# A change to a kernel

A Trainium2 kernel in raw Bass. Each change is traced through the code before it is run; then its result is given, and at the end why.

## The inputs

From the reference program:

~~~python
D_MODEL = 1024
BATCH = 1
SEQ = 512
DEPTH = 1
CHUNK = 64
N_PREV_CHUNKS = 8
BAND = (N_PREV_CHUNKS + 1) * CHUNK
HEAD_DIM = 64
H_A = 8
H_B = 4
V_DIM_B = 2 * HEAD_DIM
W_A = H_A * HEAD_DIM
QK_B = H_B * 2 * HEAD_DIM
W_B = H_B * V_DIM_B
REL_CLIP = 128
N_REL = 2 * REL_CLIP + 1
ROT_DIM = HEAD_DIM // 4
ROPE_THETA = 500000.0
D_FF = 4 * D_MODEL
Q_BLOCK = 128
LN_EPS = 1e-5
RMS_EPS = 1e-5
NEG_INF = -1e30
DEEPNORM_ALPHA = (2.0 * DEPTH) ** 0.25
DEEPNORM_BETA = (8.0 * DEPTH) ** -0.25
N_GATES = 2
IN_COLS = 3 * W_A + 2 * QK_B + W_B + N_GATES * D_MODEL
GDN_HEADS = 4
GDN_HEAD_DIM = 128
GDN_WIDTH = GDN_HEADS * GDN_HEAD_DIM
GDN_CONV = 4
GDN_CHUNK = 64
DIL_HEADS = 8
DIL_HEAD_DIM = 64
DIL_WIDTH = DIL_HEADS * DIL_HEAD_DIM
DIL_PATTERNS = ((128, 1), (512, 4), (2048, 16))
BAND_BLOCK = 128
MIX_WIDTH = GDN_WIDTH + DIL_WIDTH
IN_COLS_2 = 3 * GDN_WIDTH + GDN_WIDTH + 2 * GDN_HEADS + 3 * DIL_WIDTH
D_FF_2 = 2816
FFN_CONV = 3
EPS = 1e-6
_drawn_inputs = setup_inputs
def setup_inputs(seed=0):
    out = dict(first_inputs(seed))
    for name, value in second_inputs(seed + 1).items():
        if name != "x":
            out[name + "_2"] = value
    return out
def setup_inputs(seed=0):
    import zlib
    import numpy as np
    out = dict(_drawn_inputs(seed))
    spreads = {}
    factors = {'b_gate': 5.35,
     'rel_bias': 2.824,
     'lambda_q1': 64.0,
     'lambda_q2': 3.346,
     'lambda_k2': 5.142,
     'subln_g': 3.553,
     'norm1_w_2': 3.73,
     'gdn_norm_w_2': 6.157,
     'norm2_w_2': 10.81,
     'final_norm_w_2': 8.017}
    for name, (base, spread) in spreads.items():
        noise = np.random.default_rng([zlib.crc32(name.encode()), seed]).standard_normal(out[name].shape)
        drawn = base * np.exp(spread * noise) if base else spread * noise
        out[name] = __import__('jax').numpy.asarray(drawn.astype(out[name].dtype))
    for name, factor in factors.items():
        out[name] = (out[name] * factor).astype(out[name].dtype)
    return out
~~~

## The kernel

This version passes the check below. Parts that the changes do not touch are left out, as marked.

~~~python
import math
from contextlib import ExitStack
import numpy as np
import concourse.bass as bass
from concourse import mybir
F32 = mybir.dt.float32
F32R = mybir.dt.float32r
I32 = mybir.dt.int32
ALU = mybir.AluOpType
ACT = mybir.ActivationFunctionType
AX = mybir.AxisListType
S = 512
D = 1024
ALPHA = 2.0 ** 0.25
# ... lines 15 to 53 left out
    mult = ((dist >= 0) & (dist <= 128)).astype(np.float64)
# ... lines 55 to 61 left out
PANELS = [("w_in", i) for u in range(4) for i in (u, 4 + u, 8 + u)]
# ... lines 63 to 66 left out
def ff_order(total, group, ahead):
    seq, done, groups = [], 0, -(-total // group)
# ... lines 69 to 88 left out
PANELS += [("w_o_2", i) for i in range(8)]
for _kind, _i in FF2:
    if _kind == "up":
        PANELS += [("w_up", _i), ("w_up", 22 + _i)]
# ... lines 93 to 98 stand in the diff
LOW_AT = 3
def steps_of(name):
    return {"w_down_end": 6}.get(name, 8)
# ... lines 102 to 105 left out
STEPS_DECAYS = (2, 3, 3)
STEPS_INVERSE = (4, 4, 4)
# ... lines 108 to 114 stand in the diff
        while later:
            later.pop(0)()
    def run(gens, n):
        while n > 0 and gens:
# ... lines 119 to 123 left out
    def load_weights():
        do("load", st["loads"])
        st["loads"] += 1
    def ready_weights(upto):
# ... lines 128 to 139 stand in the diff
        ready_weights(n + HL)
        if st["lows"] <= n:
            low_weights()
        st["taken"] += 1
        return n
    def project(name, i, steps=0, flush_at=3, then=None, between=()):
        n = take(name, i)
        many = steps_of(name)
        do("panel", n)
        for p, k in enumerate(k_order(name)):
            do("mm", n, k)
            if p == many - 1:
# ... lines 152 to 157 stand in the diff
                if q == p:
                    do(*item)
            if p < many - 1:
                run(side, steps * (p + 1) // many - steps * p // many)
        if then is not None:
# ... lines 163 to 168 stand in the diff
            do("panel", n)
        many = steps_of(names[0][0])
# ... lines 171 to 260 left out
    first = [take("w_in", i) for i in (0, 4, 8)]
# ... lines 262 to 317 left out
        for half in (range(4), range(4, 8)):
# ... lines 319 to 328 left out
    def residual(name, tag, sums):
        first = project_first([(name, i) for i in range(BEGUN)], 4)
# ... lines 331 to 334 left out
    def layer_norm(norm, high, low):
# ... lines 336 to 348 left out
        for i in range(8):
# ... lines 350 to 362 left out
            if i == 4:
                ready_weights(st["taken"] + HL)
                low_weights()
# ... lines 366 to 381 stand in the diff
    layer_norm(1, "splitx2", "lowx2")
    do("ring", "P", (0, 1, 2, 4))
    do("ring", "O", (6,))
# ... lines 385 to 527 left out
    first = project_first([("w_o_2", i) for i in range(BEGUN)], 0, (
# ... lines 529 to 546 left out
    for kind, i in FF2:
# ... lines 548 to 559 left out
        else:
            if started:
                taps3()
            if i == 2:
                flush()
                first = project_first([("w_down_end", m) for m in range(BEGUN)])
# ... lines 566 to 602 left out
def at(*item):
    return RANK[item]
# ... lines 605 to 647 left out
for _shared, _kinds in SHARED.items():
    _count = 0
    for _item in WORK:
# ... lines 651 to 657 stand in the diff
           "scan1": "C", "scan2": "C", "scano": "Q", "scan2odd": "Q", "gated": "T", "sums2": "S", "rowcopy": "X", "idle": "S"}
SECOND = {"decay2": ("kk", "kq"), "scan2": ("scan2odd",)}
PAIRED = ("inv0", "inva", "invb", "solve", "solvek")
def place_banks():
    rings, bank, before, holds = {"X": (5,), "Q": (7,), "U": (7,)}, {}, {}, {}
    turn = dict.fromkeys("PSTOXQUCDI", 0)
    def place(item):
        ring = RING_OF[item[0]]
        b = rings[ring][turn[ring] % len(rings[ring])]
        turn[ring] += 1
        bank[item] = b
        before[item] = holds.get(b)
# ... lines 670 to 721 left out
GATE_HOMES = (41, 42, 43, 44, 45, 46, 47, 32, 33, 34, 35, 20, 21, 37, 38, 39)
STRIP_B, COS, SIN, ANG, TURN = 36, 37, 38, 39, 40
# ... lines 724 to 729 stand in the diff
DEC, EG, LT, AT, GT = 32, 8, 24, 20, 32
STATE, UU, STRIP_D = 8, 10, 48
# ... lines 732 to 738 stand in the diff
for _name, _n in (("soft", 96), ("freq", 2), ("lam", 8), ("lt", 128), ("sub", 1), ("half", 16), ("warm", 1), ("ss", 32),
                  ("ln", 32), ("rms", 16), ("cw", 48), ("rn", 32), ("ba", 32), ("bet", 16), ("al", 16), ("e1", 16),
# ... lines 741 to 748 left out
    def wait_ge(self, sem, value):
        if value > self.seen.get(sem.name, 0):
            self.e.wait_ge(sem, value)
            self.seen[sem.name] = value
# ... lines 753 to 759 left out
def build(nc, a, out):
    ctx = ExitStack()
# ... lines 762 to 767 stand in the diff
            pass
        Xf = sb("Xf", [128, 12, 512])
        Wraw = sb("Wraw", [128, RAW, 1024])
        Whi = sb("Whi", [128, HL, 1024], F32R)
        Wlo = sb("Wlo", [128, HL, 1024], F32R)
# ... lines 773 to 777 left out
        SG = Signals(nc, ctx)
# ... lines 779 to 783 left out
        def F(i):
            return Fm[:, i, :] if i < XF else Xf[:, i - XF, :]
        def R(i):
# ... lines 787 to 792 stand in the diff
            return sm[:, SM[name] + first:SM[name] + first + n]
# ... lines 794 to 807 left out
        def half(r):
# ... lines 809 to 817 left out
        XT, XN = slice(0, 256), slice(256, 512)
# ... lines 819 to 840 left out
        def features(name, i, k):
# ... lines 842 to 845 left out
            if name == "w_o_2":
                return R(gated_home(k)), R(gated_home(k) + 1)
            if name == "w_o":
# ... lines 849 to 856 stand in the diff
            return tuple(R(j) for j in HID2[(8 * g + k) % 9])
        def parts_of(name, i, k):
# ... lines 859 to 864 left out
            if name == "w_o":
# ... lines 866 to 874 stand in the diff
                if k < 4:
# ... lines 876 to 879 left out
            j = (8 * (i // 8) if name == "w_down" else 16) + k
            return (SG["hid2_hi"], at("gated2", j)), (SG["hid2_lo"], at("gated2", j))
        def high_part(n, k):
# ... lines 883 to 888 stand in the diff
                for kind in ("plain", "ropein", "gate"):
# ... lines 890 to 893 left out
            if name == "w_o":
# ... lines 895 to 902 stand in the diff
                if i < 16:
# ... lines 904 to 906 left out
                return SG["mixed2"], at("mixed2", n)
# ... lines 908 to 914 stand in the diff
            if j >= 6:
                w.wait_ge(SG["out_p"], j - 5)
            else:
                w.wait_ge(SG["out_v"], j + 1)
# ... lines 919 to 924 stand in the diff
                if PANELS[i[0]][0] == "w_down_end":
                    return [(SG["down2_b"], at("down2b", *i))]
                return [(SG["merge_b"], at("merge", PANELS[i[0]][1]))]
# ... lines 928 to 1018 left out
        def summed(tag, j):
# ... lines 1020 to 1026 stand in the diff
                return SG["mixed2"], at("mixed2", NTH["w_o_2", j])
            if tag == 4:
                return SG["down2"], at("down2", NTH["w_down_end", j])
# ... lines 1030 to 1056 left out
        def q_freed(w, u, j):
            if 4 <= u < 8 and j < 2:
                w.wait_ge(SG["scored"], at("score", u - 4, 7))
            if 2 <= u < 8 and j == 2:
                w.wait_ge(SG["vturned"], at("vturn", u - 2))
        def tensor_engine(e):
# ... lines 1063 to 1068 stand in the diff
                if BEFORE[item] is not None:
                    for s, v in let_go(BEFORE[item]):
                        w.wait_ge(s, v)
            for what, *i in WORK:
                if what == "mm":
                    n, k = i
                    name, j = PANELS[n]
                    w.wait_ge(SG["w_hi"], n + 1)
                    w.wait_ge(*low_part(n))
                    split = name == "w_ab" and k >= 4
# ... lines 1079 to 1082 left out
                    for part in parts_of(name, j, k):
                        w.wait_ge(*part)
                    b = bank("panelb" if split else "panel", n)
                    hi, lo = (x[:, n % HL, 128 * k:128 * k + 128] for x in (Whi, Wlo))
                    b = b[:, tokens_of(name, j)]
                    xh, xl = (x[:, tokens_of(name, j)] for x in features(name, j, k))
                    order = k_order(name)
                    first = k == order[0] or (split and k == 4)
                    last = k == order[-1]
                    mm(b, lo, xh, first, False)
                    mm(b, hi, xl, False, False)
# ... lines 1094 to 1099 stand in the diff
                        bank_free("panelb", n)
                    hi, lo = (x[:, n % HL, 128 * k:128 * k + 128] for x in (Whi, Wlo))
                    xh, xl = (x[:, LATER] for x in features(*PANELS[n], k))
# ... lines 1103 to 1108 left out
                elif what == "mmhigh":
# ... lines 1110 to 1114 left out
                    high, _ = parts_of(name, j, k)
                    w.wait_ge(*high)
                    hi, lo = (x[:, n % HL, 128 * k:128 * k + 128] for x in (Whi, Wlo))
                    mm(bank("panel", n), hi, features(name, j, k)[0], k == 0, False)
                    w.wait_ge(*((SG["first_lo"], 1) if n == 0 and k < 4 else low_part(n)))
                    mm(bank("panel", n), lo, features(name, j, k)[0], False, False)
                elif what == "mmlow":
                    n, k = i
                    name, j = PANELS[n]
                    _, low = parts_of(name, j, k)
                    w.wait_ge(*low)
                    last = k == steps_of(name) - 1
                    m = mm(bank("panel", n), Whi[:, n % HL, 128 * k:128 * k + 128], features(name, j, k)[1], False, last)
                    if last:
                        m.then_inc(SG["panel"], 1)
# ... lines 1130 to 1418 left out
        def scalar_engine(e):
            w = Waits(e)
# ... lines 1421 to 1435 stand in the diff
                    e.dma_start(F(j), a["x"][128 * j:128 * j + 128, :]).then_inc(SG[f"x_landed{j}"], 16)
                elif what == "splitfirst":
                    w.wait_ge(SG["first_landed"], 16)
                    act(Whi[:, 0, 0:512], Wraw[:, 0, 0:512]).then_inc(SG["first_hi"], 1)
                elif what == "xsplit":
                    j, = i
                    w.wait_ge(SG[f"x_landed{j}"], 16)
                    act(R(2 * j), F(j)).then_inc(SG["x_hi"], 1)
                elif what == "plain":
# ... lines 1445 to 1448 left out
                    act(F(HOMES[u][j]), b, scale=0.125 if j == 0 else 1.0).then_inc(SG["plain"], 1)
                elif what == "ropein":
# ... lines 1451 to 1454 left out
                    act(F(HOMES[u][j]), b, scale=0.125 if j == 0 else 1.0).then_inc(SG["ropein"], 1)
                elif what == "vturn":
                    u, = i
                    w.wait_ge(SG["vturned"], at("vturn", u))
                    if 4 <= u < 8:
                        w.wait_ge(SG["valued"], at("value", u - 4, 3))
                    if u == 8:
                        w.wait_ge(*sig("baturned", "baturn"))
                    act(F(HOMES[u][3]), bank("vturn", u)).then_inc(SG["vt"], 1)
# ... lines 1464 to 1501 left out
                elif what == "feat":
                    u, = i
                    w.wait_ge(SG["feated"], at("feat", u))
                    act(R(16 + 2 * u).rearrange("p (r n) -> p r n", n=4), bank("feat", u).rearrange("p (n r) -> p r n", n=4),
                        scale=small("sub")).then_inc(SG["feat_hi"], 1)
# ... lines 1507 to 1518 left out
                elif what == "merge":
                    j, = i
                    w.wait_ge(SG["gates_added"], at("merge", j))
                    act(R(2 * j), F(GATE_HOMES[j])).then_inc(SG["merged_hi"], 1)
                elif what == "sum":
# ... lines 1524 to 1534 left out
                    else:
# ... lines 1536 to 1538 left out
                        cols = sum_cols(tag, j)
                        act(F(SQ + r % 3)[:, cols], sum_src(tag, j)[:, cols], ACT.Square).then_inc(SG["sq"], 1)
# ... lines 1541 to 1544 left out
                elif what == "affine":
# ... lines 1546 to 1548 left out
                    w.wait_ge(SG["y_hi" if norm == 0 else "x2_hi"], j + 1)
                    act(F(j), F(j), ACT.Identity, bias=col(b, j), scale=col(g, j)).then_inc(SG["affine"], 1)
                elif what == "splity":
# ... lines 1552 to 1567 stand in the diff
                    w.wait_ge(*sig("gains", "gains"))
                    act(R(2 * j), F(j), ACT.Identity, bias=small("gains", 8 + j), scale=small("gains", j)).then_inc(SG["x2_hi"], 1)
# ... lines 1570 to 1575 left out
                elif what == "rmsrows" and i[0] != 4:
                    t_, = i
                    of, cols = ("rowcopy", LATER) if t_ == 5 else ("rmsrows", slice(0, 512))
                    w.wait_ge(*sig(of, "rmsrows", t_))
                    act(F({2: R1, 3: R2, 5: R3}[t_])[:, cols], bank(of, t_)[:, cols]).then_inc(SG["a_norm"], 1)
                elif what == "convin":
# ... lines 1582 to 1586 left out
                    act(F(CT + j % 4), F(CU + j % 3), scale=small("cw", 4 * CONVS[j] + 3)).then_inc(SG["tap3"], 1)
# ... lines 1588 to 1684 left out
                elif what == "gated":
                    h, = i
                    if h % 2:
                        w.wait_ge(SG["gatedz"], at("gated", h))
                        for z in (h - 1, h):
                            act(R(gated_home(z)), F(Z[z])).then_inc(SG["gated_hi"], 1)
                elif what == "splitx3":
                    j, = i
                    w.wait_ge(SG["mixed2"], at("mixed2", NTH["w_o_2", j]))
                    act(R(2 * j), F(X2 + j), scale=col("n2", j)).then_inc(SG["x3_hi"], 1)
                elif what == "conv3":
# ... lines 1696 to 1701 left out
                    act(F(C3 + r % 6), F(U3 + r % 3), scale=col("fconv", 3 * m + 2)).then_inc(SG["tap2"], 1)
                elif what == "gated2":
                    j, = i
                    g = RANK["conv3", j] - 1
                    w.wait_ge(SG["taps3"], 2 * (g + 1))
# ... lines 1707 to 1713 stand in the diff
                elif what == "final":
                    m, = i
                    w.wait_ge(SG["down2"], at("down2", NTH["w_down_end", m]))
                    x = F(X2 + m)[:, tokens_of("w_down_end", m)]
                    act(x, x, scale=col("nf", m)).then_inc(SG["final"], 1)
                elif what == "finalb":
                    m, = i
                    w.wait_ge(SG["down2_b"], at("down2b", NTH["w_down_end", m]))
                    x = F(X2 + m)[:, LATER]
                    act(x, x, scale=col("nf", m)).then_inc(SG["final_b"], 1)
        def vector_engine(e):
            w = Waits(e)
            steps = [0]
            def tt(o, x, y, op):
                return e.tensor_tensor(o, x, y, op)
# ... lines 1729 to 1732 left out
            def stt(o, x, s, y, op0, op1):
                return e.scalar_tensor_tensor(out=o, in0=x, scalar=s, in1=y, op0=op0, op1=op1)
            def own(instruction):
                steps[0] += 1
# ... lines 1737 to 1748 stand in the diff
                elif what == "lowfirst":
                    w.wait_ge(SG["first_hi"], 1)
                    tt(Wlo[:, 0, 0:512], Wraw[:, 0, 0:512], Whi[:, 0, 0:512].bitcast(F32), ALU.subtract).then_inc(SG["first_lo"], 1)
                elif what == "xsplit":
                    j, = i
                    w.wait_ge(SG["x_hi"], at("xsplit", j))
                    tt(R(2 * j + 1), F(j), R(2 * j).bitcast(F32), ALU.subtract).then_inc(SG["x_lo"], 1)
# ... lines 1756 to 1817 left out
                    e.tensor_tensor_reduce(p, bank("score", u, j)[:, 0:n], strip[:, 512 - n:512], 1.0, LOW, ALU.add, ALU.max,
                                           mx).then_inc(SG["masked"], 1)
# ... lines 1820 to 1860 left out
                elif what == "feat":
                    u, = i
                    w.wait_ge(SG["feat_hi"], at("feat", u))
                    hi, lo = (x.rearrange("p (r n) -> p r n", n=4) for x in (R(16 + 2 * u), R(17 + 2 * u)))
# ... lines 1865 to 1905 left out
                elif what == "centre":
# ... lines 1907 to 1911 left out
                    tt(F(j), F(j), bank("means", norm), ALU.subtract).then_inc(SG["centred"], 1)
# ... lines 1913 to 1919 left out
                elif what == "lnstat":
# ... lines 1921 to 1923 left out
                    stt(var, bank("lnstat", norm)[:, 0:4], 1e-5, var, ALU.add, ALU.subtract).then_inc(SG["v_norm"], 1)
# ... lines 1925 to 1937 left out
                elif what == "lowy":
                    j, = i
# ... lines 1940 to 1966 stand in the diff
                    w.wait_ge(SG["normed"], at("normed", norm, j))
                    ts(F(j), F(j), col("ln2_g", j), ALU.mult, col("ln2_b", j), ALU.add).then_inc(SG["affine_v"], 1)
                elif what == "lowx2":
# ... lines 1970 to 1972 left out
                    stt(R(2 * j + 1), F(j), col("n1", j), R(2 * j).bitcast(F32), ALU.mult, ALU.subtract).then_inc(SG["x2_lo"], 1)
                elif what == "wba":
                    w.wait_ge(SG["cg"], 64)
                    b, n1 = F(WBA)[:, 0:256].rearrange("p (k f) -> p k f", k=8), par[:, PCOLS["n1"]:PCOLS["n1"] + 8]
                    tt(b, b, n1.unsqueeze(2).broadcast_to([128, 8, 32]), ALU.mult).then_inc(SG["v_small"], 1)
# ... lines 1978 to 1987 left out
                elif what == "baf":
                    w.wait_ge(SG["betas"], 2)
                    w.wait_ge(*sig("rows", "rmsrows", 2))
                    tt(F(BAF), bank("babank"), F(R1), ALU.mult).then_inc(SG["v_small"], 1)
                elif what == "baturn":
                    w.wait_ge(*sig("baturned", "baturn"))
                    e.tensor_copy(small("ba", 0, 32), bank("baturn")[:, 0:32]).then_inc(SG["v_small"], 1)
# ... lines 1995 to 2104 left out
                elif what == "invb":
# ... lines 2106 to 2110 left out
                    cols = slice(0, 512) if n < 5 else XT
# ... lines 2112 to 2168 left out
                elif what == "gated":
# ... lines 2170 to 2174 left out
                    if j % 2 == 0:
                        parts = ((even[:, :, 0, :], b[:, :, 0, :]), (odd[:, 0:3, 1, :], b[:, 1:4, 1, :]),
                                 (odd[:, 3, 1, :], b[:, 0, 1, :]))
                    else:
                        parts = ((odd[:, :, 0, :], b[:, :, 0, :]), (even[:, :, 1, :], b[:, :, 1, :]))
# ... lines 2180 to 2214 left out
                elif what == "gated2":
                    j, = i
                    g = RANK["conv3", j] - 1
                    hi, lo = (R(s) for s in HID2[j % 9])
                    w.wait_ge(SG["hid2_hi"], at("gated2", j))
                    tt(lo, F(C3 + g % 6), hi.bitcast(F32), ALU.subtract).then_inc(SG["hid2_lo"], 1)
                elif what == "down2":
# ... lines 2222 to 2230 left out
                    cols = tokens_of(*PANELS[n])
# ... lines 2232 to 2253 left out
        def pool_engine(e):
            w = Waits(e)
            def tt(o, x, y, op):
                return e.tensor_tensor(o, x, y, op)
# ... lines 2258 to 2260 left out
            for what, *i in WORK:
# ... lines 2262 to 2274 left out
                elif what == "sum":
# ... lines 2276 to 2282 left out
                    if 0 < j < 7:
                        w.wait_ge(SG["sq"], at("sum", tag, j))
                        if j > 1:
# ... lines 2286 to 2291 stand in the diff
                    w.wait_ge(SG["cg"], 64)
                    tt(by_tile(decay_mask(h)), every_tile(cg(G_INC)[:, 0:64], 64), each_column(small("ngc", 4 * h, 4), 64),
                       ALU.add).then_inc(SG["decaymask"], 1)
                elif what == "lower":
# ... lines 2296 to 2300 left out
                    tt(by_tile(inverse(h)[:, XT]), every_tile(cg(G_ID)[:, 0:64], 64), by_tile(F(level_home(h, 0))[:, 0:256]),
                       ALU.subtract).then_inc(SG["xt_first"], 1)
# ... lines 2303 to 2329 left out
                elif what == "store" and i[0] >= 6:
# ... lines 2331 to 2334 left out
                    tt(x, x, F(R3)[:, LATER], ALU.mult).then_inc(SG["out_p"], 1)
        def sync_engine(e):
# ... lines 2337 to 2339 left out
            for what, *i in WORK:
                if what == "load":
                    n, = i
                    name, j = PANELS[n]
                    width = 128 * steps_of(name)
# ... lines 2345 to 2350 stand in the diff
                    else:
                        dma(SG[f"landed{n % RAW}"], Wraw[:, n % RAW, 0:width], a[name][j])
# ... lines 2353 to 2373 left out
                elif what == "strip":
                    u, = i
                    if u >= 2:
                        w.wait_ge(SG["masked"], at("score", u - 2, 7))
                    for m in range(2):
                        dma(SG[f"strip{2 * (u % 2) + m}"], F(32 + 2 * (u % 2) + m), a["relb"][2 * u + m])
                elif what == "subln":
# ... lines 2381 to 2386 stand in the diff
                    dma(SG["cg"], F(WBA)[:, 0:256], a["w_ba"])
# ... lines 2388 to 2411 left out
        def _(e):
            sync_engine(e)
        @block.scalar
        def _(e):
            scalar_engine(e)
        @block.vector
        def _(e):
            vector_engine(e)
        @block.gpsimd
        def _(e):
            pool_engine(e)
        @block.tensor
        def _(e):
            tensor_engine(e)
def panels(w):
    k, n = w.shape
# ... lines 2428 to 2433 stand in the diff
    falling = np.concatenate([np.repeat(rel[:, 256:257], 383, axis=1), rel[:, :0:-1]], axis=1)
    return np.ascontiguousarray(np.stack([falling[:, 127 - p:639 - p] for p in range(128)], axis=1))
def kernel(**inputs):
# ... lines 2437 to 2441 left out
    arrays = {
        "x": np.ascontiguousarray(v["x"][0].T),
        "w_in": panels(w_in),
# ... lines 2445 to 2451 stand in the diff
        "w_up": panels(v["w_up_2"][0]),
        "w_down": by_group(v["w_down_2"][0], 0, 16, 8),
# ... lines 2454 to 2474 left out
~~~

## The check

Each version is built for the chip and then run in the instruction-level simulator with its race detector on. The run must end, and the outputs must be finite and agree with the reference within bounds. A version can fail by a data race, a semaphore race, a deadlock, NaN or inf, wrong values, a read of memory that it has not written, or a refusal by the build. The simulator fills memory that was never written with NaN and refuses most reads of bytes that still belong to an earlier tile.

## Change 1, to the kernel above

~~~diff
--- before.py
+++ after.py
@@ -93,6 +93,15 @@
     else:
         PANELS += [("w_down" if _i < 2 else "w_down_end", 8 * (_i % 2 if _i < 2 else 0) + m) for m in range(8)]
 NTH = {p: n for n, p in enumerate(PANELS)}
+DOUBLE = ("w_ff2",)
+PAIRS = [n for n, (name, i) in enumerate(PANELS) if name in DOUBLE and i % 2 == 0]
+PAIR_NO = {n: r for r, n in enumerate(PAIRS)}
+def pair_of(n):
+    name, i = PANELS[n]
+    return n - i % 2 if name in DOUBLE else None
+PRODUCTS = (1, 2, 5, 6, 4, 3, 7)
+def product_end(n, p):
+    return 7 * PAIR_NO[n] + PRODUCTS.index(p) + 1
 RAW = 4
 HL = 4
 BEGUN = 3
@@ -108,7 +117,7 @@
 STEPS_SCAN = (16,)
 def order_of_work():
     work, side, later = [], [], []
-    st = {"loads": 0, "splits": 0, "lows": 0, "taken": 0, "done": 0}
+    st = {"loads": 0, "splits": 0, "lows": 0, "taken": 0, "done": 0, "sums": 0, "parts": 0, "pairs": 0}
     def do(*item):
         work.append(item)
     def flush():
@@ -128,12 +137,21 @@
         while st["splits"] < min(len(PANELS), upto) and st["splits"] - HL < st["done"]:
             while st["loads"] < min(len(PANELS), st["splits"] + RAW):
                 load_weights()
-            do("split", st["splits"])
+            n = st["splits"]
+            do("split", n)
             st["splits"] += 1
+            if pair_of(n) == n - 1:
+                do("blocks", n - 1)
+                st["sums"] += 1
     def low_weights(upto=None):
         while st["lows"] < (st["splits"] if upto is None else min(upto, st["splits"])):
             do("low", st["lows"])
             st["lows"] += 1
+    def sum_parts(upto):
+        while st["parts"] < upto and st["parts"] // 2 < st["sums"]:
+            do("blocksplit", PAIRS[st["parts"] // 2], st["parts"] % 2)
+            do("blocklow", PAIRS[st["parts"] // 2], st["parts"] % 2)
+            st["parts"] += 1
     def take(name, i):
         n = st["taken"]
         assert PANELS[n] == (name, i), (PANELS[n], name, i)
@@ -152,6 +170,7 @@
                 st["done"] = n + 1
             if p == LOW_AT:
                 low_weights()
+                sum_parts(2 * st["pairs"] + 2)
             if p == flush_at:
                 flush()
             for q, *item in between:
@@ -163,6 +182,32 @@
             do(*then)
         run(side, steps - steps * (many - 1) // many)
         return n
+    def seven_products(name, i):
+        n = take(name, i)
+        take(name, i + 1)
+        r = st["pairs"]
+        for bank in ("total", "single", "fifth"):
+            do(bank, n)
+        sum_parts(2 * r + 1)
+        do("product", n, 1)
+        sum_parts(2 * r + 2)
+        low_weights(st["taken"] + 1)
+        do("fold", n, 1)
+        do("product", n, 2)
+        low_weights()
+        do("product", n, 5)
+        do("fold", n, 5)
+        do("product", n, 6)
+        do("fold", n, 6)
+        sum_parts(2 * r + 3)
+        do("product", n, 4)
+        do("fold", n, 4)
+        do("product", n, 3)
+        do("fold", n, 3)
+        do("product", n, 7)
+        do("fold", n, 7)
+        st["pairs"] += 1
+        st["done"] = n + 2
     def project_first(names, skew=0, between=(), lows=None, apart=False):
         ns = [take(*x) for x in names]
         for n in ns:
@@ -366,16 +411,21 @@
     residual("w_o", "mixed", 0)
     layer_norm(0, "splity", "lowy")
     first = project_first([("w_ff1", i) for i in range(3)], apart=True)
+    do("ring", "P", (3, 7, 1, 2, 4, 0))
     for kind, i in FF1:
         if kind == "up":
             n = first[i] if i < 3 else project("w_ff1", i)
             do("relu2", i)
+            if i % 2:
+                do("hidden", i // 2)
+            if i < 8:
+                do("alpha", i)
         else:
-            for m in range(8):
-                n = project("w_ff2", 8 * i + m)
-                do("down", n)
+            for m in range(0, 8, 2):
+                seven_products("w_ff2", 8 * i + m)
                 if i == 3:
                     do("sum", 1, m)
+                    do("sum", 1, m + 1)
     do("gdnconsts")
     do("stripd")
     do("gains")
@@ -651,7 +701,7 @@
         for _name in _kinds.get(_item, _kinds.get(_item[0], ())):
             _count += 1
             VALUES[(_name, *_item)] = _shared, _count
-RING_OF = {"panel": "P", "panelb": "P", "score": "S", "babank": "S", "baturn": "S", "vturn": "T", "turn": "T",
+RING_OF = {"total": "P", "single": "P", "fifth": "P", "panel": "P", "panelb": "P", "score": "S", "babank": "S", "baturn": "S", "vturn": "T", "turn": "T",
            "feat": "T", "obank": "O", "vtok": "O", "means": "O", "lnrows": "O", "rmsrows": "O",
            "lnmean": "S", "lnstat": "X", "rmsstat": "X", "tokens2": "U", "turnk": "U", "turnq": "U", "decay1": "D", "kk": "S",
            "kq": "T", "inv0": "D", "inva": "I", "invb": "I", "solve": "I", "solvek": "I",
@@ -724,6 +774,7 @@
 JUNK = 31
 SUM1, SUM2, SQ, SUM1_ALL = 22, 23, 24, 27
 RELU, SQUARE = 28, 31
+HID_LATE, BLOCK_HI, BLOCK_LO, BLOCKS, SUMS = 8, 18, 35, 39, 43
 CG, WBA, R1 = 45, 44, 38
 KTM, VTM, QTM, GK, GQ = 0, 4, 8, 12, 16
 CU, CT, BAF = 20, 23, 28
@@ -732,7 +783,6 @@
 Z, ZZ, JUNK_D = (29, 30, 36, 37), (28, 39), 46
 X2 = 12
 U3, C3, R2, R3 = 24, 27, 39, 40
-HID = [(2 * j, 2 * j + 1) for j in range(8)] + [(32, 33)]
 HID2 = [(16 + 2 * j, 17 + 2 * j) for j in range(9)]
 SM = {}
 _at = 0
@@ -762,6 +812,8 @@
     with ctx:
         def sb(name, shape, dt=F32):
             return ctx.enter_context(nc.sbuf_tensor(name, shape, dt))
+        with nc.sbuf_tensor("Er", [128, 49, 512], F32R) as Er:
+            pass
         Fm = sb("Fm", [128, 49, 512])
         Rm = sb("Rm", [128, 22, 512], F32R)
         with nc.sbuf_tensor("Xr", [128, 12, 512], F32R) as Xr:
@@ -787,6 +839,40 @@
             return Rm[:, i, :] if i < 22 else Xr[:, i - 22, :]
         def G(i):
             return Xf[:, i, :]
+        EARLIER, LATER = slice(0, 256), slice(256, 512)
+        def hidden_home(q, n):
+            i = 7 * (q % 4) + n
+            return R(i) if i < 16 else R(i + 16) if i < 18 else Er[:, HID_LATE + i - 18, :]
+        def hidden_part(q, n):
+            if n == 3:
+                both = hidden_home(q, 6)
+                return both[:, EARLIER], both[:, LATER]
+            return hidden_home(q, 2 * n), hidden_home(q, 2 * n + 1)
+        def moving(q, p):
+            n, cols = {1: (3, slice(0, 256)), 2: (0, EARLIER), 3: (0, LATER), 5: (1, EARLIER), 7: (1, LATER),
+                       6: (2, EARLIER), 4: (2, LATER)}[p]
+            return tuple(x[:, cols] for x in hidden_part(q, n))
+        def moving_made(q, p):
+            return 4 * q + {1: 1, 2: 2, 3: 2, 5: 3, 7: 3, 6: 4, 4: 4}[p]
+        def hidden_free(q, n):
+            g = q // 4 - 1
+            return product_end(NTH["w_ff2", 8 * g + 6], {3: 1, 0: 3, 1: 7, 2: 4}[n])
+        def two(ap):
+            return ap.rearrange("p n c -> p (n c)")
+        def combined(half):
+            i = 2 * half
+            return (two(Er[:, BLOCK_HI + i:BLOCK_HI + i + 2, :]), two(Er[:, BLOCK_LO + i:BLOCK_LO + i + 2, :]),
+                    two(Fm[:, BLOCKS + i:BLOCKS + i + 2, :]))
+        def stationary(n, p):
+            if p in (1, 2, 4):
+                slot, first = (n % HL, 0 if p == 1 else 512) if p < 3 else ((n + 1) % HL, 512)
+                return tuple(x[:, slot, first:first + 512] for x in (Whi, Wlo))
+            half, first = {5: (0, 0), 6: (0, 512), 3: (1, 0), 7: (1, 512)}[p]
+            return tuple(x[:, first:first + 512] for x in combined(half)[0:2])
+        def fold_end(n, p):
+            return 6 * PAIR_NO[n] + (1, 5, 6, 4, 3, 7).index(p) + 1
+        def loaded(n):
+            return SG[f"landed{n % RAW}"], 16 * (n // RAW + 1)
         def bank(*item):
             return banks[BANK[item]][:, :]
         def small(name, first=0, n=1):
@@ -849,8 +935,6 @@
                 return R(2 * k), R(2 * k + 1)
             if name == "w_ff1":
                 return R(16 + 2 * k), R(17 + 2 * k)
-            if name == "w_ff2":
-                return tuple(R(j) for j in HID[(8 * (i // 8) + k) % 9])
             if name in ("w_in_2", "w_up"):
                 return R(2 * k), R(2 * k + 1)
             g = i // 8 if name == "w_down" else 2
@@ -866,9 +950,6 @@
                 return (SG["merged_hi"], at("merge", k)), (SG["merged_lo"], at("mergelow", k))
             if name == "w_ff1":
                 return (SG["y_hi"], at("splity", k)), (SG["y_lo"], at("lowy", k))
-            if name == "w_ff2":
-                j = 8 * (i // 8) + k
-                return (SG["hid_hi"], at("relu2", j)), (SG["hid_lo"], at("relu2", j))
             if name == "w_in_2":
                 return (SG["x2_hi"], at("splitx2", k)), (SG["x2_lo"], at("lowx2", k))
             if name == "w_o_2":
@@ -883,6 +964,10 @@
             return (SG["first_hi"], 1) if n == 0 and k < 4 else (SG["w_hi"], n + 1)
         def low_part(n):
             return SG["w_lo"], at("low", n)
+        def finished(n):
+            if pair_of(n) is not None:
+                return SG["product"], product_end(pair_of(n), 2 if pair_of(n) == n else 4)
+            return SG["panel"], n + 1 - sum(2 for m in PAIRS if m < n)
         def emptied(n):
             name, i = PANELS[n]
             if name == "w_in":
@@ -895,8 +980,6 @@
                 return SG["mixed"], at("mixed", n)
             if name == "w_ff1":
                 return SG["relu"], at("relu2", i)
-            if name == "w_ff2":
-                return SG["down"], at("down", n)
             if name == "w_in_2":
                 if i < 12:
                     return SG["convin"], at("convin", CONVS.index(i))
@@ -908,7 +991,6 @@
             if name == "w_up":
                 return SG["conv3in"], at("conv3", i)
             return SG["down2"], at("down2", n)
-        EARLIER, LATER = slice(0, 256), slice(256, 512)
         def tokens_of(name, j):
             return EARLIER if name == "w_down_end" and j >= 4 else slice(0, 512)
         def store(e, w, j):
@@ -919,6 +1001,8 @@
             e.dma_start(out[128 * j:128 * j + 128, LATER], F(X2 + j)[:, LATER]).then_inc(SG["stored_odd" if j % 2 else "stored"], 16)
         def let_go(item):
             kind, i = item[0], item[1:]
+            if kind in ("total", "single", "fifth"):
+                return [(SG["fold"], fold_end(*i, {"total": 7, "single": 4, "fifth": 3}[kind]))]
             if kind == "panel":
                 return [emptied(*i)]
             if kind == "panelb":
@@ -1020,7 +1104,7 @@
             if tag == 0:
                 return SG["mixed"], at("mixed", NTH["w_o", j])
             if tag == 1:
-                return SG["down"], at("down", NTH["w_ff2", 24 + j])
+                return SG["fold"], fold_end(NTH["w_ff2", 24 + j - j % 2], 7 if j % 2 else 3)
             if tag == 2:
                 return affined(1, j)
             if tag == 3:
@@ -1063,6 +1147,8 @@
             w = Waits(e)
             def mm(o, l, r, first=True, last=True):
                 return e.matmul(o, l, r, start=first, stop=last)
+            def add(o, l, r, first=False, last=False):
+                return e.matmul(o, l, r, start=first, stop=last, skip_group_check=True)
             def tr(o, x):
                 return e.transpose(o, x, ident)
             def bank_free(*item):
@@ -1094,6 +1180,34 @@
                     m = mm(b, hi, xh, False, last or (name == "w_ab" and k == 3))
                     if last:
                         m.then_inc(SG["panel"], 1)
+                elif what == "product":
+                    n, p = i
+                    r, g = PAIR_NO[n], PANELS[n][1] // 8
+                    if p in (1, 2, 4):
+                        of = n + 1 if p == 4 else n
+                        w.wait_ge(SG["w_hi"], of + 1)
+                        w.wait_ge(*low_part(of))
+                    else:
+                        w.wait_ge(SG["block_hi"], 2 * r + (1 if p > 4 and p < 7 else 2))
+                        w.wait_ge(SG["block_lo"], 2 * r + (1 if p > 4 and p < 7 else 2))
+                    if p in (1, 2, 5):
+                        bank_free({1: "total", 2: "single", 5: "fifth"}[p], n)
+                    else:
+                        if p != 4:
+                            w.wait_ge(SG["fold"], fold_end(n, {6: 1, 3: 5, 7: 6}[p]))
+                    o = bank({1: "total", 6: "total", 7: "total", 2: "single", 4: "single", 5: "fifth", 3: "fifth"}[p], n)
+                    o = o[:, LATER if p == 4 else EARLIER]
+                    hi, lo = stationary(n, p)
+                    for k in range(4):
+                        q = 4 * g + k
+                        w.wait_ge(SG["hid_hi"], moving_made(q, p))
+                        w.wait_ge(SG["hid_lo"], moving_made(q, p))
+                        xh, xl = moving(q, p)
+                        s = slice(128 * k, 128 * k + 128)
+                        add(o, lo[:, s], xh, p in (1, 2, 5) and k == 0)
+                        add(o, hi[:, s], xl)
+                        m = add(o, hi[:, s], xh, False, k == 3)
+                    m.then_inc(SG["product"], 1)
                 elif what == "mmb":
                     n, k = i
                     if k == 0:
@@ -1421,15 +1535,15 @@
             def act(o, x, func=ACT.Copy, **kw):
                 return e.activation(o, x, func, **kw)
             def panel(n):
-                w.wait_ge(SG["panel"], n + 1)
+                w.wait_ge(*finished(n))
                 return bank("panel", n)
             for what, *i in WORK:
                 if what == "split":
                     n, = i
-                    part = slice(512 if n == 0 else 0, 128 * steps_of(PANELS[n][0]))
-                    w.wait_ge(SG[f"landed{n % RAW}"], 16 * (n // RAW + 1))
+                    part = slice(512 if n == 0 or pair_of(n) == n - 1 else 0, 128 * steps_of(PANELS[n][0]))
+                    w.wait_ge(*loaded(n))
                     if n >= HL:
-                        w.wait_ge(SG["panel"], n - HL + 1)
+                        w.wait_ge(*finished(n - HL))
                     act(Whi[:, n % HL, part], Wraw[:, n % RAW, part]).then_inc(SG["w_hi"], 1)
                 elif what == "loadx" and i[0] in (0, 1):
                     j, = i
@@ -1552,16 +1666,35 @@
                     j, = i
                     w.wait_ge(SG["normed"], at("normed", 0, j))
                     act(R(16 + 2 * j), F(j), ACT.Identity, bias=col("ln1_b", j), scale=col("ln1_g", j)).then_inc(SG["y_hi"], 1)
+                elif what == "blocksplit":
+                    n, half_ = i
+                    r = PAIR_NO[n]
+                    w.wait_ge(SG["blocks"], 4 * r + 2 * half_ + 2)
+                    if r > 0:
+                        w.wait_ge(SG["product"], product_end(PAIRS[r - 1], 7 if half_ else 6))
+                    hi, _, raw = combined(half_)
+                    act(hi, raw).then_inc(SG["block_hi"], 1)
                 elif what == "relu2":
                     j, = i
                     b = panel(NTH["w_ff1", j])
                     if j >= 3:
                         w.wait_ge(SG["squared"], j - 2)
                     act(F(RELU + j % 3), b, ACT.Relu).then_inc(SG["relu"], 1)
-                    w.wait_ge(SG["squared"], j + 1)
-                    if j >= 9:
-                        w.wait_ge(SG["panel"], NTH["w_ff2", 8 * ((j - 9) // 8) + 7] + 1)
-                    act(R(HID[j % 9][0]), F(SQUARE + j % 3)).then_inc(SG["hid_hi"], 1)
+                elif what == "alpha":
+                    j, = i
+                    w.wait_ge(SG["y_lo"], at("lowy", j))
+                    act(F(j), F(j), scale=ALPHA).then_inc(SG["alpha"], 1)
+                elif what == "hidden":
+                    q, = i
+                    f, b = F(SQUARE + 2 * q % 4), F(SQUARE + 2 * q % 4 + 1)
+                    for n, of in ((3, f[:, EARLIER]), (0, b), (1, F(SUMS)), (2, F(SUMS + 1))):
+                        if n in (0, 3):
+                            w.wait_ge(SG["squared"], 2 * q + (1 if n == 3 else 2))
+                        else:
+                            w.wait_ge(SG["hid_sums"], 3 * q + (1 if n == 1 else 3))
+                        if q >= 4:
+                            w.wait_ge(SG["product"], hidden_free(q, n))
+                        act(hidden_part(q, n)[0], of).then_inc(SG["hid_hi"], 1)
                 elif what == "splitx2":
                     j, = i
                     w.wait_ge(SG["normed"], at("normed", 1, j))
@@ -1707,7 +1840,7 @@
                     act(F(C3 + g % 6), F(C3 + g % 6), ACT.Silu).then_inc(SG["silu"], 1)
                     w.wait_ge(SG["hidden2"], at("gated2", j))
                     if j >= 9:
-                        w.wait_ge(SG["panel"], NTH["w_down", 8 * ((j - 9) // 8) + 7] + 1)
+                        w.wait_ge(*finished(NTH["w_down", 8 * ((j - 9) // 8) + 7]))
                     act(R(HID2[j % 9][0]), F(C3 + g % 6)).then_inc(SG["hid2_hi"], 1)
                 elif what == "store" and i[0] % 2:
                     store(e, w, *i)
@@ -1737,12 +1870,12 @@
                 instruction.then_inc(SG["v_step"], 1)
                 w.wait_ge(SG["v_step"], steps[0])
             def panel(n, item="panel"):
-                w.wait_ge(SG["panel"], n + 1)
+                w.wait_ge(*finished(n))
                 return bank(item, n)
             for what, *i in WORK:
                 if what == "low":
                     n, = i
-                    part = slice(512 if n == 0 else 0, 128 * steps_of(PANELS[n][0]))
+                    part = slice(512 if n == 0 or pair_of(n) == n - 1 else 0, 128 * steps_of(PANELS[n][0]))
                     w.wait_ge(SG["w_hi"], n + 1)
                     hi, lo = (x[:, n % HL, part] for x in (Whi, Wlo))
                     tt(lo, Wraw[:, n % RAW, part], hi.bitcast(F32), ALU.subtract).then_inc(SG["w_lo"], 1)
@@ -1940,27 +2073,67 @@
                     w.wait_ge(*affined(0, j))
                     w.wait_ge(SG["y_hi"], at("splity", j))
                     tt(R(17 + 2 * j), F(j), R(16 + 2 * j).bitcast(F32), ALU.subtract).then_inc(SG["y_lo"], 1)
+                elif what == "blocks":
+                    n, = i
+                    r = PAIR_NO[n]
+                    a11, a12 = Wraw[:, n % RAW, 0:512], Wraw[:, n % RAW, 512:1024]
+                    a21, a22 = Wraw[:, (n + 1) % RAW, 0:512], Wraw[:, (n + 1) % RAW, 512:1024]
+                    s1, s2, s4, s3 = (F(BLOCKS + j) for j in range(4))
+                    w.wait_ge(*loaded(n))
+                    w.wait_ge(*loaded(n + 1))
+                    if r > 0:
+                        w.wait_ge(SG["block_lo"], 2 * r - 1)
+                    tt(s1, a21, a22, ALU.add).then_inc(SG["blocks"], 1)
+                    w.wait_ge(SG["blocks"], 4 * r + 1)
+                    tt(s2, s1, a11, ALU.subtract).then_inc(SG["blocks"], 1)
+                    w.wait_ge(SG["blocks"], 4 * r + 2)
+                    if r > 0:
+                        w.wait_ge(SG["block_lo"], 2 * r)
+                    tt(s4, a12, s2, ALU.subtract).then_inc(SG["blocks"], 1)
+                    tt(s3, a11, a21, ALU.subtract).then_inc(SG["blocks"], 1)
+                elif what == "blocklow":
+                    n, half_ = i
+                    w.wait_ge(SG["block_hi"], 2 * PAIR_NO[n] + half_ + 1)
+                    hi, lo, raw = combined(half_)
+                    tt(lo, raw, hi.bitcast(F32), ALU.subtract).then_inc(SG["block_lo"], 1)
                 elif what == "relu2":
                     j, = i
                     w.wait_ge(SG["relu"], at("relu2", j))
-                    if j >= 3:
-                        w.wait_ge(SG["hid_hi"], j - 2)
-                    f = F(SQUARE + j % 3)
-                    tt(f, F(RELU + j % 3), F(RELU + j % 3), ALU.mult).then_inc(SG["squared"], 1)
-                    w.wait_ge(SG["hid_hi"], j + 1)
-                    hi, lo = (R(s) for s in HID[j % 9])
-                    tt(lo, f, hi.bitcast(F32), ALU.subtract).then_inc(SG["hid_lo"], 1)
-                elif what == "down":
-                    n, = i
-                    g, m = PANELS[n][1] // 8, PANELS[n][1] % 8
-                    b = panel(n)
-                    if g == 0:
-                        w.wait_ge(SG["y_hi"], m + 1)
-                        w.wait_ge(SG["y_lo"], m + 1)
-                        stt(F(m), F(m), ALPHA, b, ALU.mult, ALU.add).then_inc(SG["down"], 1)
+                    if j >= 4:
+                        w.wait_ge(SG["hid_sums"], 3 * (j // 2 - 1))
+                        w.wait_ge(SG["hid_lo"], 4 * (j // 2 - 2) + 2)
+                    tt(F(SQUARE + j % 4), F(RELU + j % 3), F(RELU + j % 3), ALU.mult).then_inc(SG["squared"], 1)
+                elif what == "hidden":
+                    q, = i
+                    f, b = F(SQUARE + 2 * q % 4), F(SQUARE + 2 * q % 4 + 1)
+                    for m, (n, of) in enumerate(((3, f[:, EARLIER]), (0, b), (1, F(SUMS)), (2, F(SUMS + 1)))):
+                        w.wait_ge(SG["hid_hi"], 4 * q + m + 1)
+                        hi, lo = hidden_part(q, n)
+                        tt(lo, of, hi.bitcast(F32), ALU.subtract).then_inc(SG["hid_lo"], 1)
+                elif what == "fold":
+                    n, p = i
+                    m = PANELS[n][1] % 8
+                    w.wait_ge(SG["product"], product_end(n, p))
+                    w.wait_ge(SG["alpha"], m + 2)
+                    if p == 1:
+                        x, b = F(m)[:, EARLIER], bank("total", n)[:, EARLIER]
+                    elif p == 5:
+                        x, b = F(m + 1)[:, LATER], bank("fifth", n)[:, EARLIER]
+                    elif p == 6:
+                        x, b = F(m)[:, LATER], bank("total", n)[:, EARLIER]
+                    elif p == 4:
+                        w.wait_ge(SG["fold"], fold_end(n, 1))
+                        x, b = Fm[:, m:m + 2, EARLIER], bank("single", n).rearrange("p (n c) -> p n c", n=2)
+                    elif p == 3:
+                        w.wait_ge(SG["fold"], fold_end(n, 6))
+                        x, b = F(m)[:, LATER], bank("fifth", n)[:, EARLIER]
                     else:
-                        w.wait_ge(SG["down"], at("down", NTH["w_ff2", 8 * g - 8 + m]))
-                        tt(F(m), F(m), b, ALU.add).then_inc(SG["down"], 1)
+                        w.wait_ge(SG["fold"], fold_end(n, 4))
+                        x = F(m + 1).rearrange("p (n c) -> p n c", n=2)
+                        b = bank("total", n)[:, EARLIER].unsqueeze(1).broadcast_to([128, 2, 256])
+                    if PAIR_NO[n] >= 4:
+                        w.wait_ge(SG["fold"], fold_end(PAIRS[PAIR_NO[n] - 4], 7))
+                    tt(x, x, b, ALU.add).then_inc(SG["fold"], 1)
                 elif what == "affinev":
                     norm, j = i
                     w.wait_ge(SG["x2_hi"], j + 1)
@@ -2286,6 +2459,19 @@
                             w.wait_ge(SG["sum2"], sum2_count(tag, j) - 1)
                         cols = sum_cols(tag, j)
                         tt(F(SUM2)[:, cols], F(SUM2)[:, cols], F(SQ + sq_rank(tag, j) % 3)[:, cols], ALU.add).then_inc(SG["sum2"], 1)
+                elif what == "hidden":
+                    q, = i
+                    t = SQUARE + 2 * q % 4
+                    b = F(t + 1)
+                    w.wait_ge(SG["squared"], 2 * q + 2)
+                    if q > 0:
+                        w.wait_ge(SG["hid_lo"], 4 * q)
+                    halves = F(SUMS).rearrange("p (n c) -> p n c", n=2)
+                    tt(halves, Fm[:, t:t + 2, LATER], F(t).rearrange("p (n c) -> p n c", n=2), ALU.subtract).then_inc(SG["hid_sums"], 1)
+                    w.wait_ge(SG["hid_sums"], 3 * q + 1)
+                    tt(F(SUMS + 1)[:, EARLIER], b[:, LATER], F(SUMS)[:, EARLIER], ALU.subtract).then_inc(SG["hid_sums"], 1)
+                    w.wait_ge(SG["hid_sums"], 3 * q + 2)
+                    tt(F(SUMS + 1)[:, LATER], b[:, EARLIER], F(SUMS + 1)[:, EARLIER], ALU.subtract).then_inc(SG["hid_sums"], 1)
                 elif what == "decaymask":
                     h, = i
                     w.wait_ge(*sig("kend_arg", "gates2", 5))
@@ -2345,6 +2531,8 @@
                     if n >= RAW:
                         w.wait_ge(SG["w_hi"], n - RAW + 1)
                         w.wait_ge(*low_part(n - RAW))
+                        if pair_of(n - RAW) is not None:
+                            w.wait_ge(SG["blocks"], 4 * PAIR_NO[pair_of(n - RAW)] + 4)
                     if n == 0:
                         dma(SG["first_landed"], Wraw[:, 0, 0:512], a[name][j][:, 0:512])
                         dma(SG["landed0"], Wraw[:, 0, 512:width], a[name][j][:, 512:width])
@@ -2381,6 +2569,7 @@
                     dma(SG["strip_bd"], F(STRIP_B), a["strips"][:, 0:512])
                 elif what == "gdnconsts":
                     w.wait_ge(SG["gates_added"], at("merge", 7))
+                    w.wait_ge(SG["hid_lo"], 4 * 16)
                     for t in range(3):
                         width = min(512, N_G * 128 - 512 * t)
                         dma(SG["cg"], F(CG + t)[:, 0:width], a["cg"][:, 512 * t:512 * t + width])
@@ -2428,6 +2617,9 @@
     return np.ascontiguousarray(w.reshape(k // 128, 128, n // 128, 128).transpose(2, 1, 0, 3)).reshape(n // 128, 128, k)
 def by_group(w, first, last, group):
     return np.concatenate([panels(w[128 * g:128 * (g + group)]) for g in range(first, last, group)])
+def halves(w):
+    k, n = w.shape
+    return np.ascontiguousarray(w.reshape(k // 1024, 4, 2, 128, n).transpose(0, 2, 1, 3, 4)).reshape(k, n)
 def columns(v):
     return v.reshape(-1, v.shape[-1] // 128, 128).transpose(2, 1, 0).reshape(128, -1)
 def by_distance(rel):
@@ -2445,7 +2637,7 @@
         "w_ab": np.concatenate([panels(v["w_branch_a"][0]), panels(v["w_branch_b"][0])], axis=2),
         "w_o": panels(v["w_out"][0]),
         "w_ff1": panels(v["w_ff1"][0]),
-        "w_ff2": by_group(v["w_ff2"][0], 0, 32, 8),
+        "w_ff2": by_group(halves(v["w_ff2"][0]), 0, 32, 8),
         "w_in_2": panels(np.concatenate([w_in_2[:, :2048], w_in_2[:, 2056:]], axis=1)),
         "w_ba": np.pad(w_in_2[:, 2048:2056].reshape(8, 128, 8).transpose(1, 0, 2), ((0, 0), (0, 0), (0, 24))).reshape(128, 256),
         "w_o_2": panels(v["w_out_2"][0]),
~~~

### Trace

1. Hunks, in order.
- `PAIRS`, `pair_of`, `product_end`: 16 pairs of `w_ff2` panels, seven `product` increments each.
- `ready_weights` emits `blocks` after the split of an odd panel; `sum_parts` emits `blocksplit` and `blocklow`, also from `project` at `LOW_AT`.
- `seven_products` replaces `project` plus `down`; ring P becomes (3, 7, 1, 2, 4, 0); new items `hidden`, `alpha`.
- `RING_OF`: `total`, `single`, `fifth` in ring P.
- Homes: hidden 8..17, block high 18..21, block low 35..38, `BLOCKS` 39..42, `SUMS` 43..44; `HID` removed.
- `Er`, an F32R tensor opened and closed just before `Fm`; helpers `hidden_home` to `loaded`.
- `finished`, `let_go`, `summed` move to `product` and `fold`.
- TensorE: `product`. ScalarE: half split of odd panels, `blocksplit`, `alpha`, `hidden`. VectorE: `blocks`, `blocklow`, `relu2` on four squares, `hidden`, `fold`. GpSimd: `hidden`.
- Sync: loads wait on `blocks`; `gdnconsts` waits `hid_lo` 64. Host: `halves` reorders `w_ff2` rows.

2. Is the algebra right? `halves` puts even hidden chunks in columns 0:512 of a panel, odd chunks in 512:1024. With `f` even and `b` odd: `SUMS` = (f late − f early, b late − f late) = T1, T3; `SUMS + 1` = (b late − T1, b early − T2) = T2, −T4. Weights: s1 = a21 + a22, s2 = s1 − a11, s4 = a12 − s2, s3 = a11 − a21. `stationary` and `moving` pair s1·T1 (5), s2·T2 (6), s4·b late (3), s3·T3 (7), a22·(−T4) (4). Folds: `F(m)` early gets P1 and P2; `F(m)` late gets P1+P6 and P5+P3; `F(m + 1)` early gets −a22·T4 and P1+P6+P7; `F(m + 1)` late gets P5 and P1+P6+P7. These are the four output blocks.

3. Does product 4 add onto stale PSUM? It writes `single[:, LATER]` without `first`. The Trainium skill, "PSUM — Partial Sum Buffer", states that a first matmul clears the written-bits of the whole bank and that a later matmul overwrites where the bit is clear. Product 2 starts that bank, so product 4 overwrites. Products 6, 3 and 7 wait `fold_end(n, {6: 1, 3: 5, 7: 6}[p])` before writing a bank a fold reads. Three consecutive ring turns give three distinct banks.

4. Operand legality and names. GpSimd `hidden` touches only `Fm`. Each fold has one PSUM input. `Er` is written by `act(hi, raw)`, `act(hidden_part...)` and the low subtractions before any read under that name. `hidden_home` for q = 3 runs i = 21..27, giving `Er` 11..17, clear of 18. The first half of an odd panel's `Whi` slot is left unwritten, and `stationary` reads only column 512 onward of slot `(n + 1) % HL`. How `Signals` allots seven new semaphores lies in lines left out.

5. The hidden chain. ScalarE gives `hid_hi` 4q+1..4q+4 in order n = 3, 0, 1, 2, matching `moving_made`. For j = 4, VectorE overwrites `F(31)` after `hid_sums` 3 and `hid_lo` 2, which cover all readers from q = 0. GpSimd overwrites `SUMS` for q = 1 after `hid_lo` 4. The last, q = 15, brings `hid_lo` to 64, the value `gdnconsts` awaits before loading `WBA` = 44 = `SUMS + 1`. The removed `down` waits on `y_hi` and `y_lo` return through `alpha`, which waits `y_lo`; folds wait `alpha` m+2.

6. `finished`: a panel after k pairs waits `panel` n+1−2k, since products never raise `panel`. Slot n is last read by product 2, slot n+1 by product 4, as `finished` says. `Wraw` reuse waits `blocks` 4r+4. Other uses of `SG["panel"]` may sit in lines left out.

7. Where does `blocks` fall in `WORK` relative to `blocklow`? Let N be the first `w_ff2` panel. `take(n)` calls `ready_weights(n + HL)`, `HL = 4`, limited by `st["splits"] - HL < st["done"]`.
- `take(N−2)`, done = N−2: splits reach N+1, so `blocks` for r = 0 is emitted, sums = 1. At `LOW_AT`, `sum_parts(2)` emits parts 0 and 1.
- `take(N−1)`: split N+2.
- Pair 0, `take(N)`, done = N: split N+3, `blocks` for r = 1, sums = 2. It waits `block_lo` 1 and 2, both raised by earlier items. `take(N+1)`: N+4−4 < N is false, nothing more.
- In pair 0, `sum_parts(1)` and `sum_parts(2)` add nothing; `sum_parts(2 * r + 3)` = 3 emits part 2 (pair 1, half 0). Then `st["done"] = n + 2` = N+2.
- Pair 1, `take(N+2)`: upto = N+6. Split N+4 passes (N < N+2), split N+5 passes (N+1 < N+2). The assert in `take` and `for m in range(0, 8, 2)` make N+4 and N+5 the panels `w_ff2` 4 and 5, so `pair_of(n) == n - 1` holds and `blocks` for r = 2 is emitted.
- Only three parts stand in `WORK` at this point. Part 3 (pair 1, half 1) comes from `sum_parts(2 * r + 2)` = 4, after `do("product", n, 1)` of pair 1.

8. Run `blocks` for r = 2 on VectorE. `w.wait_ge(SG["block_lo"], 2 * r - 1)` is 3: met. s1 and s2 are written, `blocks` reaches 10. Then `w.wait_ge(SG["block_lo"], 2 * r)` asks for 4. The only increment of `block_lo` is `tt(lo, raw, hi.bitcast(F32), ALU.subtract).then_inc(SG["block_lo"], 1)` in `blocklow`, on VectorE itself, and the fourth such instruction stands later in the same stream. The Trainium skill, "PSUM — Partial Sum Buffer", states that the VectorE queue is strictly first in, first out, so that instruction cannot pass the wait. `block_lo` stays at 3 on every schedule.

9. Following it out: `fold` 1 of pair 1 sits behind the stuck wait, so product 6 of pair 1 never sees `fold` 7; loads waiting `blocks` 12 stall; ScalarE and GpSimd then stall on their next dependent waits. The last pair is never reached.

10. Anything failing before that point? In pair 0, `blocksplit` of pair 1 half 0 waits `blocks` 6 and product 6 of pair 0, both emitted earlier, and overwrites `Er` 18..19 only after products 5 and 6 have read them. `blocks` r = 0 writes `F(39..42)`, former gate homes (39, 41, 42) and the old `TURN` (40), after VectorE has waited on `relu`, downstream of the first layer norm and the merge. Folds 4, 3 and 7 wait on folds 1, 6 and 4 for the bytes they share; fold 4's count also covers fold 5. No earlier fault shows in the printed lines.

11. Weighing. The algebra, banks and buffer guards close. One fault is certain regardless of timing: `blocks` of the third pair waits on VectorE for `block_lo` 4, which only a later VectorE instruction raises. A refusal at build over semaphores or operands would come first but rests on unseen lines. The forecast is a deadlock at the start of the second pair of `w_ff2`.

Verdict before the run: it deadlocks (chance of passing: 3 in 100).

### Result

The version deadlocked.

~~~text
DeadlockException: Deadlock detected!
simulate(): machine quiescent with 35 timeline(s) still parked — deadlock:
  core 0 I-1575: parked on SemWait { wait: SyncWait { sync_type: semaphore, id: 178, ant_name: Some("s_product"), wait_mode: sem_ge_imm, wait_value: Some(11), wait_reg: None }, receive_overhead_ns: 8 }
  core 0 I-337: parked on SemWait { wait: SyncWait { sync_type: semaphore, id: 113, ant_name: Some("s_w_lo"), wait_mode: sem_ge_imm, wait_value: Some(70), wait_reg: None }, receive_overhead_ns: 0 }
  core 0 I-4094: parked on SemWait { wait: SyncWait { sync_type: semaphore, id: 234, ant_name: Some("s_block_lo"), wait_mode: sem_ge_imm, wait_value: Some(4), wait_reg: None }, receive_overhead_ns: 7 }
  core 0 I-6316: parked on SemWait { wait: SyncWait { sync_type: semaphore, id: 174, ant_name: Some("s_squared"), wait_mode: sem_ge_imm, wait_value: Some(10), wait_reg: None }, receive_overhead_ns: 8 }
  core 0 I-9162: parked on SemWait { wait: SyncWait { sync_type: semaphore, id: 179, ant_name: Some("s_fold"), wait_mode: sem_ge_imm, wait_value: Some(7), wait_reg: None }, receive_overhead_ns: 29 }
[cut]
~~~

## Trying a fix

Step 8 found it: `s_block_lo` parked at 4 is `blocks` of the third pair, ahead of the `blocklow` that raises it. `s_fold` 7 and `s_squared` 10 wait downstream. `ready_weights` must emit the earlier pairs' outstanding parts before each `blocks`.

~~~diff
--- before.py
+++ after.py
@@ -142,4 +142,5 @@
             st["splits"] += 1
             if pair_of(n) == n - 1:
+                sum_parts(2 * st["sums"])
                 do("blocks", n - 1)
                 st["sums"] += 1
~~~

Before `blocks` of pair r the new call places parts up to 2r, so `block_lo` 2r is raised earlier in the VectorE stream. The added part waits for product 7 of pair r−2, already emitted because `done` has reached pair r−1. Later `sum_parts` calls skip it through the shared counter. The residual risk is a fault the deadlock hid: homes of the `Er` tiles, bank turns, or waits on `panel` in lines left out. Chance of passing: 77 in 100.

The patched version passed the check.

The run confirms the order of the work list in the simulator; the patched version was not run on a chip. The patch cures the fault: the guard stays and its count is now raised earlier in the stream. It gives up placing the previous pair's second `blocksplit` and `blocklow` after product 1. The cause's "must" is too strong: `sum_parts(2 * r + 4)` after `do("fold", n, 7)` would, by the printed code, also place them in time; that variant was not run.

## Why change 1 failed

An engine that issues in order can wait on its own count only for increments that stand earlier in its stream; the in-order issue of VectorE comes from the Trainium skill, "PSUM — Partial Sum Buffer", the rest from the code. Before the change, the look-ahead gave VectorE only `low`, which waits on ScalarE's `w_hi`, and `down` waited on `down` increments of the previous group. A chip would hang too (not run), since the count cannot be reached on any schedule.

The trace in hindsight. The forecast of the trace was right, by the real cause; steps 7 and 8 decided it. Step 9's "loads waiting `blocks` 12 stall" names the wrong wait: the load of N+8 first meets `w.wait_ge(*low_part(n - RAW))`, and the `low` of N+4 stands behind the stuck VectorE wait, so that load never reaches its wait on `blocks`. The message shows `s_w_lo` 70 for I-337, likely that load. Steps 4 and 6 left `Signals` and other uses of `panel` open, and step 7 assumed the left-out `FF1` order. The run of the patched version passed with those lines as they are. The trace named no second fault, and none showed.

To carry over. When a work item waits on a semaphore raised only by its own engine, above all one emitted from a look-ahead routine, run the work list by hand past the first trips and count the increments that stand before the wait in that engine's stream.
